# A change to a kernel

A Trainium2 kernel in raw Bass. Each change is traced through the code before it is run; then its result is given, and at the end why.

## The inputs

From the reference program:

~~~python
D_MODEL = 1024
BATCH = 1
SEQ = 512
DEPTH = 2
GRID_W = 64
CTX_LEN = 256
N_EVEN = (DEPTH + 1) // 2
N_ODD = DEPTH // 2
EPS = 1e-6
ML_HEADS = 4
ML_DK = 64
ML_DV = 128
ML_CHUNK = 64
SC_WIDTH = D_MODEL // 2
CONV_K = 3
HYB_SIZES = (ML_HEADS * ML_DK, ML_HEADS * ML_DK, ML_HEADS * ML_DV, ML_HEADS * ML_DV, 4 * ML_HEADS, SC_WIDTH, SC_WIDTH, SC_WIDTH)
HYB_IN = sum(HYB_SIZES)
HYB_OUT = ML_HEADS * ML_DV + SC_WIDTH
ATT_HEADS = 16
KV_HEADS = 4
HEAD_DIM = 64
ATT_IN = (ATT_HEADS + 2 * KV_HEADS) * HEAD_DIM
Q_BLOCK = 128
ROPE_THETA = 10000.0
MLP_HIDDEN = 4 * D_MODEL
MEM_LEN = 256
ROPE_THETA_2 = 500000.0
MLA_HEADS = 8
MLA_NOPE = 64
MLA_ROPE = 32
MLA_V = 64
MLA_Q_LORA = 384
MLA_KV_LORA = 256
DIFF_HEADS = 8
DIFF_D = 64
DIFF_ROT = DIFF_D // 4
MEM_HEADS = 4
MEM_HD = 128
N_BRANCH = 3
D_FF = 4 * D_MODEL
DEEPNORM_ALPHA = (2 * DEPTH) ** 0.25
DEEPNORM_BETA = (8 * DEPTH) ** -0.25
LN_EPS = 1e-5
MLA_OUT = MLA_HEADS * MLA_V
DIFF_QK = DIFF_HEADS * 2 * DIFF_D
def setup_inputs(seed=0):
    out = dict(first_inputs(seed))
    for name, value in second_inputs(seed + 1).items():
        if name != "x":
            out[name + "_2"] = value
    return out
def setup_inputs(seed=0):
    import zlib
    import numpy as np
    out = dict(_drawn_inputs(seed))
    spreads = {}
    factors = {'mlstm_norm_g': 5.931,
     'q_norm_g': 8.0,
     'k_norm_g': 8.0,
     'b_gate_2': 8.0,
     'mla_q_norm_2': 8.0,
     'mla_kv_norm_2': 8.0,
     'mla_w_uq_2': 3.527,
     'diff_lambda_2': 5.394,
     'diff_subln_2': 8.0}
    for name, (base, spread) in spreads.items():
        noise = np.random.default_rng([zlib.crc32(name.encode()), seed]).standard_normal(out[name].shape)
        drawn = base * np.exp(spread * noise) if base else spread * noise
        out[name] = __import__('jax').numpy.asarray(drawn.astype(out[name].dtype))
    for name, factor in factors.items():
        out[name] = (out[name] * factor).astype(out[name].dtype)
    return out
~~~

## The kernel

This version passes the check below. Parts that the changes do not touch are left out, as marked.

~~~python
from contextlib import ExitStack, contextmanager
import concourse.bass as bass
from concourse import mybir
F32, F32R, I32 = mybir.dt.float32, mybir.dt.float32r, mybir.dt.int32
ACT, ALU, AXX = mybir.ActivationFunctionType, mybir.AluOpType, mybir.AxisListType.X
P = 128
D, KT = 1024, 8
CTX, SEQ = 256, 512
TOK = CTX + SEQ
HALF = TOK // 2
X0 = CTX
EPS, LN_EPS = 1e-6, 1e-5
# ... lines 13 to 18 left out
WORDS = 1024
# ... lines 20 to 22 left out
class Count:
    def __init__(self, credit=0):
        self.base, self.k = credit, 0
    def next(self, n=1):
        self.k += n
        return self.base + self.k
# ... lines 29 to 34 stand in the diff
        self.at, self.count, self.uses = 0, Count(), [Count() for _ in range(4)]
    def take(self, pe):
        b = self.at % 4
        self.at += 1
        pe.wait_ge(self.free[b], self.uses[b].next())
        return b
    def look(self, eng):
        b = self.at % 4
        self.at += 1
        eng.wait_ge(self.done, self.count.next())
        return b
    def skip(self, n=1):
        self.at += n
        self.count.next(n)
@contextmanager
def repeat(eng, trips, tiles, n_tiles, counts=(), chain=None):
    shape = ((1, n_tiles),) if isinstance(n_tiles, int) else n_tiles
    if tiles.free is None:
        pairs = [(tiles.count, sum(t * n for t, n in shape))]
    else:
        pairs = [(tiles.uses[b], sum(t * ((n - b + 3) // 4) for t, n in shape)) for b in range(4)]
    pairs += list(counts)
    if chain:
        pairs.append((chain[1], chain[2]))
    starts = [(c.base, c.k) for c, _ in pairs]
    tiles.at = 0
    eng.sem_inc(tiles.entered, 1)
    with eng.Fori(0, trips) as i:
        for (c, s), (b, k) in zip(pairs, starts):
            c.base, c.k = b + k + i * s, 0
        yield i
        if chain:
            eng.wait_ge(chain[0], chain[1].base + chain[1].k)
            assert chain[1].k < chain[2], chain[1].k
            eng.sem_inc(chain[0], chain[2] - chain[1].k)
            chain[1].k = chain[2]
        for c, s in pairs:
            assert c.k == s, (c.k, s, [x is c for x, _ in pairs].index(True), len(pairs))
    tiles.at = 0
    for (c, s), (b, k) in zip(pairs, starts):
        c.base, c.k = b, k + trips * s
def build(nc, a, out, n_blocks, extra):
    with ExitStack() as ctx:
        def sb(name, shape, dt=F32):
            return ctx.enter_context(nc.sbuf_tensor(name, shape, dt))
        def sem(name):
            return ctx.enter_context(nc.semaphore(name))
        psum = ctx.enter_context(nc.psum_tensor("psum", [P, 8, 512], F32))
        X = sb("X", [P, KT, TOK])
        Hh, Hl = sb("Hh", [P, KT, TOK], F32R), sb("Hl", [P, KT, TOK], F32R)
        Gh, Gl = sb("Gh", [P, KT, TOK], F32R), sb("Gl", [P, KT, TOK], F32R)
        raw = sb("raw", [P, 2, WORDS])
        Wh, Wl = sb("Wh", [P, 2, WORDS], F32R), sb("Wl", [P, 2, WORDS], F32R)
        M = sb("M", [P, 4096])
        hand = sb("hand", [P, 2, 512])
        Ph, Pl = sb("Ph", [P, 2, 512], F32R), sb("Pl", [P, 2, 512], F32R)
        Qh, Ql = sb("Qh", [P, 512], F32R), sb("Ql", [P, 512], F32R)
        Kh, Kl = sb("Kh", [P, TOK], F32R), sb("Kl", [P, TOK], F32R)
        Vh, Vl = sb("Vh", [P, 6, P], F32R), sb("Vl", [P, 6, P], F32R)
        diag = sb("diag", [P, 4, P], F32R)
        S0, S1 = sb("S0", [P, 512]), sb("S1", [P, 512])
        tab = sb("tab", [P, 4 * SEQ])
        const = sb("const", [P, CONST_COLS])
        ident, ones, bones, rot0, rot1, rot2 = (const[:, i * P:(i + 1) * P] for i in range(6))
        groups_to_rows = const[:, 6 * P:6 * P + 2]
        onesr = sb("onesr", [P, P], F32R)
        vec = sb("vec", [P, NVEC])
        lvec = sb("lvec", [P, NLVEC])
        mod = sb("mod", [P, 12, KT, 2])
        sc = sb("sc", [P, 64])
        acol = sb("acol", [P, 2, 6, 4])
# ... lines 106 to 111 stand in the diff
        arow = M[:, 3328:4096]
        w_landed = [sem("w_landed0"), sem("w_landed1")]
        w_high, w_low = sem("w_high"), sem("w_low")
        tile_done = sem("tile_done")
        bank_free = [sem(f"bank_free{b}") for b in range(4)]
        acc_done, acc_free = sem("acc_done"), sem("acc_free")
        handed, hand_free = sem("handed"), sem("hand_free")
        v_chain, a_chain = sem("v_chain"), sem("a_chain")
        for_pe, for_act = sem("for_pe"), sem("for_act")
        loaded, layer_loaded, stored = sem("loaded"), sem("layer_loaded"), sem("stored")
        masks_loaded = sem("masks_loaded")
        ada_landed = [sem(f"ada_landed{s}") for s in range(4)]
        stage_landed = [sem(f"stage_landed{s}") for s in range(ADA_SLOTS)]
# ... lines 125 to 130 stand in the diff
        pe_program(nc, block, names, n_blocks)
        @block.sync
        def _(sp):
            sp.dma_start(const[:], a["const"]).then_inc(loaded, 16)
            sp.dma_start(vec[:], a["vec"]).then_inc(loaded, 16)
            for dst, src in ((X[:, :, 0:CTX], a["ctxT"].rearrange("(k p) t -> p k t", p=P)),
                             (X[:, :, X0:TOK], a["xT"].rearrange("(k p) t -> p k t", p=P))):
                sp.dma_start(dst, src).then_inc(loaded, 16)
# ... lines 139 to 143 left out
            for s in range(2):
                sp.dma_start(raw[:, s], a["wstream"][s, :, :]).then_inc(w_landed[s], 16)
            sp.wait_ge(*ada_read[ADA_FIRST - 1])
            sp.dma_start(M[:, 3072:3328], a["masks"]).then_inc(masks_loaded, 16)
            def load_weights(i, s):
                sp.wait_ge(w_low, 2 * i + s + 1)
                sp.dma_start(raw[:, s], a["wstream"][2 * i + s, :, :]).then_inc(w_landed[s], 16)
            staged = ADA_FIRST
            for n in range(2, 28):
                while staged < ADA_BLOCKS and staged - ADA_FIRST - ADA_SLOTS < 4 * (n - 2):
# ... lines 154 to 156 left out
                    sp.dma_start(stage[:, s], a["ada"][staged, :, :]).then_inc(stage_landed[s], 16)
# ... lines 158 to 164 left out
            sp.dma_start(out.rearrange("(k p) t -> p k t", p=P), X[:, :, X0:TOK]).then_inc(stored, 16)
            sp.wait_ge(stored, 16)
        @block.gpsimd
        def _(pool):
            pool.sem_inc(w_low, 2)
            with pool.Fori(0, n_blocks // 2) as i:
                for s in range(2):
# ... lines 172 to 175 left out
                    last.then_inc(w_low, 1)
        act_program(nc, block, names, n_blocks, extra)
        dve_program(nc, block, names, a, out)
VEC, LVEC = {}, {}
for table, items in ((VEC, (("cc", 16), ("ada_b", 96), ("n1g", 16), ("n2g", 16), ("gate_b", 4), ("mg", 4), ("conv_w", 12),
# ... lines 181 to 183 left out
    at = 0
# ... lines 185 to 189 left out
def parts_of(t0, n):
    for p0, pn, c in PARTS:
        lo, hi = max(t0, p0), min(t0 + n, p0 + pn)
        if lo < hi:
            yield lo, hi, c
ML_KEYS = {0: ((0, "f"), (1, "fb"), (0, "b")), 1: tuple((kt, "fb") for kt in range(6))}
def ml_range(group, kt, d):
    n = SEQ if group else CTX
    j = kt - 2 if group else kt
# ... lines 199 to 206 stand in the diff
PI_BELOW = 3.1415925
ROUND = 1.5 * 2 ** 23
def act_program(nc, block, v, n_blocks, extra):
    X, M, hand, raw, Wh, psum, vec, lvec, sc, tab = (v[n] for n in ("X", "M", "hand", "raw", "Wh", "psum", "vec", "lvec", "sc", "tab"))
    S0, S1, D32 = v["S0"], v["S1"], v["D32"]
    handed, hand_free, a_chain, for_act = v["handed"], v["hand_free"], v["a_chain"], v["for_act"]
    @block.scalar
    def _(act):
        tiles = Tiles(v["tile_done"], v["loops_entered"])
        blocks, landed = [0], [Count(), Count()]
        slots, given, wants, own = [0], Count(), Count(), Count()
        p_slot, pv = [0], Count()
        def next_weights():
            s = blocks[0] % 2
            blocks[0] += 1
            act.wait_ge(v["w_landed"][s], landed[s].next(16))
            act.activation(Wh[:, s], raw[:, s], ACT.Copy).then_inc(v["w_high"], 1)
        def give(src, func, n, p=slice(0, P), pieces=None, **kw):
            s = slots[0] % 2
            slots[0] += 1
            act.wait_ge(hand_free, given.next())
            if pieces is None:
                pieces = ((slice(0, n), src, kw),)
            for cols, one, k in pieces:
                last = act.activation(hand[p, s, cols], one, func, **k)
# ... lines 232 to 241 stand in the diff
            next_weights()
            return b
        def used_beside_ada(n, point):
            for _ in range(n):
                b = tiles.look(act)
# ... lines 247 to 254 left out
        def norm(segs, mean=False, squared=False):
            if mean:
                from_bank(tiles.look(act), segs[0][1], ACT.Copy, scale=1.0 / D)
            if not squared:
                act.wait_ge(for_act, wants.next())
# ... lines 260 to 262 left out
        def shifted_rms(segs, layer, which):
            shift = 0 if which == 0 else 3
            for i, (t0, n, k) in enumerate((t0, n, k) for t0, n in segs for k in range(KT)):
                act.wait_ge(for_act, wants.next())
# ... lines 267 to 269 left out
                last.then_inc(handed, 1)
        def shifted_layer_norm(bcol, to_h):
            for k in range(KT):
                act.wait_ge(for_act, wants.next())
# ... lines 274 to 276 left out
                act.activation(X[:, k, X0:TOK], T, ACT.Identity, bias=bias).then_inc(handed, 1)
# ... lines 278 to 287 left out
        def attend(nk, keys_per, scale, ahead=None):
            tiles.skip(4 * keys_per)
            if ahead:
                ahead()
            for kt in range(nk):
                b = tiles.look(act)
                act.wait_ge(v["acc_done"], pv.next())
                ps = p_slot[0] % 2
                p_slot[0] += 1
                act.activation(v["Ph"][:, ps], psum[:, b, :], ACT.Exp, scale=scale)
                act.activation(psum[:, b, :], psum[:, b, :], ACT.Exp, scale=scale).then_inc(handed, 1)
        def sums(*copies):
            act.wait_ge(v["acc_done"], pv.base + (pv.k + 2))
            for dst, src in copies:
                last = act.activation(S0[dst, :], src, ACT.Copy)
            last.then_inc(handed, 1)
# ... lines 304 to 314 left out
        norm(ALL_SEGS, squared=True)
# ... lines 316 to 327 left out
        for h in range(ML_HEADS):
            point = used_beside_ada(2, point)
            point = used_beside_ada(2, point)
            for group, n in ((0, CTX), (1, SEQ)):
# ... lines 332 to 348 left out
                act.wait_ge(for_act, wants.next())
# ... lines 350 to 368 left out
        act.wait_ge(for_act, wants.next())
# ... lines 370 to 389 left out
        act.wait_ge(for_act, wants.next())
        act.dma_start(M[:, 0:512].bitcast(I32), v["a"]["pos"]).then_inc(v["layer_loaded"], 16)
        for j in range(2):
            for t in (2 * j + 1, 2 * j):
                act.wait_ge(for_act, wants.next())
                act.activation(tab[:, t * 512:(t + 1) * 512], S0[:], ACT.Sin).then_inc(v["sines"], 1)
        act.wait_ge(for_act, wants.next())
# ... lines 397 to 409 stand in the diff
            bs = []
            for j in range(2 if paired else 1):
                b = used()
                from_bank(b, SEQ, ACT.Sigmoid, bias=lvec[:, LVEC["b_gate"] + i * KT + m + j:LVEC["b_gate"] + i * KT + m + j + 1])
# ... lines 414 to 417 left out
    for _ in range(6):
# ... lines 419 to 421 left out
        from_bank(tiles.look(act), SEQ, ACT.Sqrt, scale=1.0 / n, bias=sc[:, 60:61])
    with loop(4, 24, 2, 0, 0, 8):
        for _ in range(2):
            used(3)
            tiles.skip(1)
# ... lines 427 to 455 stand in the diff
            used()
            used()
            used()
            attend(2, 1, 128 ** -0.5)
    branch(2, True)
    for m in range(KT):
        used()
    norm(X_SEGS, mean=True)
    shifted_layer_norm(LVEC["ln1_b"], True)
# ... lines 465 to 470 stand in the diff
    psum, S0, S1, M, tab, diag, onesr = (v[n] for n in ("psum", "S0", "S1", "M", "tab", "diag", "onesr"))
    ones, bones, ident, rot0, rot1, rot2 = (v[n] for n in ("ones", "bones", "ident", "rot0", "rot1", "rot2"))
    @block.tensor
    def _(pe):
        tiles = Tiles(v["tile_done"], v["loops_entered"], v["bank_free"])
        n_block, low, ready, acc = [0], Count(2), Count(), Count()
        p_slot = [0]
        def weights(width=P):
            s = n_block[0] % 2
# ... lines 480 to 487 stand in the diff
            pe.matmul(dst, a[0], b[0], start=first, stop=False)
            pe.matmul(dst, a[0], b[1], start=False, stop=False)
            return pe.matmul(dst, a[1], b[0], start=False, stop=last)
        def project(w, cols, act, t0, n, per_k=None, ks=range(KT), m=P):
            b = tiles.take(pe)
            for k in ks:
                if per_k:
                    wait_ready(per_k)
                mm = mm3(psum[0:m, b, 0:n], (w[0][:, k, cols], w[1][:, k, cols]),
                         (act[0][:, k, t0:t0 + n], act[1][:, k, t0:t0 + n]), k == ks[0], k == ks[-1])
            mm.then_inc(v["tile_done"], 1)
        def project_tokens(w, cols, act_tile, token_tiles, ks=range(KT)):
            b = tiles.take(pe)
            n = cols.stop - cols.start
            for i, tt in enumerate(token_tiles):
                for k in ks:
                    mm = mm3(psum[:, b, i * n:(i + 1) * n], (act_tile(0, k, tt), act_tile(1, k, tt)),
                             (w[0][:, k, cols], w[1][:, k, cols]), k == ks[0], k == ks[-1])
            mm.then_inc(v["tile_done"], 1)
        def exact(dst_rows, n, lhsT, rhs):
            b = tiles.take(pe)
            pe.matmul(psum[0:dst_rows, b, 0:n], lhsT, rhs, start=True, stop=True).then_inc(v["tile_done"], 1)
        H, G = (Hh, Hl), (Gh, Gl)
# ... lines 511 to 528 left out
        def attend(rows, nk, keys_per, accs, wait_acc=True, ahead=None):
            width = nk * P // keys_per
            for qb in range(4):
                for c in range(keys_per):
                    b = tiles.take(pe)
                    pe.matmul(psum[:, b, 0:width], Qh[rows, qb * P:(qb + 1) * P], Kh[rows, c * width:(c + 1) * width],
                              start=True, stop=True).then_inc(v["tile_done"], 1)
# ... lines 536 to 538 left out
            def scores(kt):
                b = tiles.take(pe)
                keys = slice(kt * P, (kt + 1) * P)
                mm3(psum[:, b, :], (Kh[rows, keys], Kl[rows, keys]), (Qh[rows, :], Ql[rows, :]), True, False)
                pe.matmul(psum[:, b, :], onesr[:], diag[:].rearrange("p b q -> p (b q)"), start=False,
                          stop=True).then_inc(v["tile_done"], 1)
# ... lines 545 to 588 left out
                    mm.then_inc(v["tile_done"], 1)
# ... lines 590 to 596 left out
            mm.then_inc(v["tile_done"], 1)
# ... lines 598 to 616 left out
            mm.then_inc(v["tile_done"], 1)
# ... lines 618 to 640 left out
                def values(kt, d, count):
                    wait_ready()
                    s = p_slot[0] % 2
                    p_slot[0] += 1
                    j = "fb".index(d)
                    lo, hi, _ = ml_range(group, kt, d)
                    c, first, last = slice(lo, hi), d not in started, count
                    started.add(d)
                    mm3(psum[:, 4 + j, c], (Vh[:, kt, :], Vl[:, kt, :]), (Ph[:, s, c], Pl[:, s, c]), first, last)
                    pe.matmul(psum[:, 6 + j, c], onesr[:], Ph[:, s, c], start=first, stop=False)
                    pe.matmul(psum[:, 6 + j, c], onesr[:], Pl[:, s, c], start=False, stop=last).then_inc(v["acc_done"], 1)
# ... lines 652 to 657 left out
                            True, True).then_inc(v["tile_done"], 1)
# ... lines 659 to 707 left out
        for m in range(KT):
            w = weights()
            project(w, slice(0, P), G, X0, SEQ)
        stats(X_SEGS)
# ... lines 712 to 718 stand in the diff
            for m in range(6):
                w = weights()
                project(w, slice(0, P), H, X0, SEQ)
            wait_ready()
            exact(96, SEQ, rot1[0:96, 0:96], S0[0:96, :])
# ... lines 724 to 729 left out
            with loop(4, 24, 2, 2 * 7, 1):
                for e in range(2):
# ... lines 732 to 736 left out
                    for k in range(3):
                        mm = mm3(psum[0:96, b, :], (uq[0][:, k], uq[1][:, k]), cq[k], k == 0, k == 2)
                    mm.then_inc(v["tile_done"], 1)
                    b = tiles.take(pe)
                    out = psum[:, b, :].rearrange("p (a t) -> p a t", a=2)
                    for k in range(2):
                        mm = mm3(out, (ukv[0][:, k], ukv[1][:, k]), ckv[k], k == 0, k == 1)
                    mm.then_inc(v["tile_done"], 1)
                    project_tokens(ukv, slice(64, 128),
                                   lambda part, k, tt: H[part][:, 2 * k + tt // 2, (tt % 2) * P:(tt % 2 + 1) * P],
                                   range(4), range(2))
                    wait_ready()
                    exact(96, SEQ, rot1[0:96, 0:96], S0[0:96, :])
# ... lines 750 to 781 stand in the diff
                    w = weights()
                    project(w, slice(0, P), H, X0, SEQ)
                    w = weights()
                    project(w, slice(0, P), G, 0, CTX)
# ... lines 786 to 789 left out
            branch(2, (weights, project, wait_ready), H, G, True)
            for m in range(KT):
                w = weights()
                project(w, slice(0, P), G, X0, SEQ, per_k=1 if m == 0 else 0)
            stats(X_SEGS, mean=True)
# ... lines 795 to 800 stand in the diff
        for _ in range(2 if paired else 1):
            project(weights(), slice(0, P), H, X0, SEQ)
        if m == 0:
            wait_ready()
# ... lines 805 to 810 left out
def dve_program(nc, block, v, a, out):
    X, M, tab, hand, psum, S0, S1 = (v[n] for n in ("X", "M", "tab", "hand", "psum", "S0", "S1"))
    Hh, Hl, Gh, Gl, Kh, Kl, Qh, Ql, Vh, Vl, Ph, Pl = (v[n] for n in ("Hh", "Hl", "Gh", "Gl", "Kh", "Kl", "Qh", "Ql", "Vh", "Vl", "Ph", "Pl"))
    vec, lvec, mod, sc, ident, ones, diag, acol = (v[n] for n in ("vec", "lvec", "mod", "sc", "ident", "ones", "diag", "acol"))
    D32, selh, masks, arow = v["D32"], v["selh"], v["masks"], v["arow"]
    chain_sem = v["v_chain"]
    @block.vector
    def _(dve):
        tiles = Tiles(v["tile_done"], v["loops_entered"])
        chain, took, pv = Count(), Count(), Count()
        slot, p_slot = [0], [0]
        A = sc[:, 0:16]
        def do(ins):
            ins.then_inc(chain_sem, 1)
            dve.wait_ge(chain_sem, chain.next())
        def tt(dst, x, y, op):
            do(dve.tensor_tensor(dst, x, y, op))
        def ts(dst, x, s0, op0, s1=None, op1=None):
            do(dve.tensor_scalar(dst, x, s0, s1, op0, op1) if op1 else dve.tensor_scalar(dst, x, s0, None, op0))
        def stt(dst, x, s, y, op0, op1):
            do(dve.scalar_tensor_tensor(out=dst, in0=x, scalar=s, in1=y, op0=op0, op1=op1))
        def cp(dst, x):
            do(dve.tensor_copy(dst, x))
        def split(hi, lo, x):
            cp(hi, x)
            tt(lo, x, hi.bitcast(F32), ALU.subtract)
        def split_to(hi, lo, x):
            ts(hi, x, 1.0, ALU.mult)
            tt(lo, x, hi.bitcast(F32), ALU.subtract)
        def take(n, p=slice(0, P)):
            dve.wait_ge(v["handed"], took.next())
            s = slot[0] % 2
            slot[0] += 1
            return hand[p, s, 0:n]
        def give_back():
            dve.sem_inc(v["hand_free"], 1)
        def look():
            b = tiles.look(dve)
            return b
        def free(b):
            dve.sem_inc(v["bank_free"][b], 1)
        def for_pe():
# ... lines 853 to 860 stand in the diff
        def bank_rstd(dst, n):
            b = look()
            rstd_of(dst, n)
            free(b)
# ... lines 865 to 875 left out
        def rms(segs, layer, which, summed=False):
            shift, scale = (0, 1) if which == 0 else (3, 4)
            T = (tab[:, 0:SEQ], tab[:, SEQ:2 * SEQ])
# ... lines 879 to 886 left out
            for j, (t0, n) in enumerate(segs):
                for k in range(KT + 1):
# ... lines 889 to 893 left out
                    if k > 0:
                        dve.wait_ge(v["handed"], took.next())
# ... lines 896 to 899 left out
        def layer_norm(gcol, bcol, to_h):
# ... lines 901 to 921 left out
            T = lambda k: M[:, k * SEQ:(k + 1) * SEQ]
# ... lines 923 to 967 left out
        def attend(nk, keys_per, ahead=None):
# ... lines 969 to 1000 left out
        def reciprocal_sums():
            dve.wait_ge(v["handed"], took.next())
            do(dve.reciprocal(S0[:], S0[:]))
# ... lines 1004 to 1007 left out
            dve.sem_inc(v["acc_free"], 1)
# ... lines 1009 to 1012 left out
        def values(b, dst, n_tiles, width):
            split(Vh[:, dst:dst + n_tiles, 0:width], Vl[:, dst:dst + n_tiles, 0:width],
                  psum[:, b, 0:n_tiles * width].rearrange("p (a d) -> p a d", d=width))
            free(b)
        dve.wait_ge(v["loaded"], 64)
        dve.sem_inc(v["acc_done"], 2)
        dve.sem_inc(v["acc_free"], 1)
# ... lines 1020 to 1094 left out
        for h in range(ML_HEADS):
# ... lines 1096 to 1112 left out
            for group, g0, n in ((0, 0, CTX), (1, X0, SEQ)):
# ... lines 1114 to 1132 left out
                T = tab[:, 0:n]
# ... lines 1134 to 1146 left out
                dve.sem_inc(v["acc_free"], 1)
# ... lines 1148 to 1203 left out
        with loop(4, 68, 30, 24, links=544) as g:
# ... lines 1205 to 1270 left out
        for_act()
        dve.wait_ge(v["layer_loaded"], 48)
        for k in range(KT):
            half = M[:, k * CTX:(k + 1) * CTX]
# ... lines 1275 to 1281 stand in the diff
                tt(sc[0:64, 16 + j:17 + j], lvec[0:64, lam + 2 * j:lam + 2 * j + 1], lvec[0:64, lam + 2 * j + 1:lam + 2 * j + 2], ALU.mult)
            for_pe()
            b = look()
            neg_lam, gain = sc[:, 18:19], sc[:, 19:20]
# ... lines 1286 to 1314 left out
            T, R = M[:, 5 * SEQ:6 * SEQ], (M[:, 6 * SEQ:7 * SEQ], M[:, 7 * SEQ:8 * SEQ])
# ... lines 1316 to 1347 left out
            def branch(n, paired):
                for_pe()
                step = 2 if paired else 1
                for m in range(0, KT, step):
                    gates = [look() for _ in range(step)]
                    for j in range(step):
                        b = look()
                        dst = M[:, (m + j) * SEQ:(m + j + 1) * SEQ]
                        if n == 0:
                            tt(dst, psum[:, b, :], take(SEQ), ALU.mult)
                        else:
                            tt(S0[:], psum[:, b, :], take(SEQ), ALU.mult)
                            tt(dst, dst, S0[:], ALU.add)
                        give_back()
# ... lines 1362 to 1416 stand in the diff
                    b = look()
                    split(Qh[:], Ql[:], psum[:, b, :])
                    free(b)
                    b = look()
# ... lines 1421 to 1428 left out
                    dve.sem_inc(v["acc_free"], 1)
# ... lines 1430 to 1437 left out
                free(b)
            layer_norm(LVEC["ln1_g"], LVEC["ln1_b"], True)
            ts(X[:, :, X0:TOK], X[:, :, X0:TOK], ALPHA, ALU.mult)
            mlp(X_SEGS, None)
# ... lines 1442 to 1447 stand in the diff
def weight_blocks(w):
    import numpy as np
    def block(m, cols, rows=slice(None), width=P):
        part = m[rows, cols:cols + width]
# ... lines 1452 to 1456 left out
    def mlp(w1, w2):
# ... lines 1458 to 1596 left out
~~~

## The check

Each version is built for the chip and then run in the instruction-level simulator with its race detector on. The run must end, and the outputs must be finite and agree with the reference within bounds. A version can fail by a data race, a semaphore race, a deadlock, NaN or inf, wrong values, a read of memory that it has not written, or a refusal by the build. The simulator fills memory that was never written with NaN and refuses most reads of bytes that still belong to an earlier tile.

## Change 1, to the kernel above

~~~diff
--- before.py
+++ after.py
@@ -29,6 +29,20 @@
 def ada_tiles(point):
     q = ADA_FIRST // 2 + point
     return (point > 0 and q - 1 < ADA_BLOCKS // 2) + (q < ADA_BLOCKS // 2)
+class DiffCounts:
+    def __init__(self):
+        self.scored, self.exps_done, self.maxima_ready, self.combined = Count(), Count(), Count(), Count()
+        self.high_done, self.low_ready, self.raw_done, self.turned_ready = Count(), Count(), Count(), Count()
+        self.operands_ready, self.values_ready = Count(), Count()
+        self.output_done, self.roots_done, self.diag_ready, self.scaled = Count(), Count(), Count(), Count()
+    def per_layer(self, engine):
+        if engine == "pe":
+            return [(self.exps_done, 32), (self.combined, 32), (self.low_ready, 8), (self.raw_done, 24),
+                    (self.operands_ready, 8), (self.values_ready, 8), (self.output_done, 8), (self.diag_ready, 8)]
+        if engine == "act":
+            return [(self.maxima_ready, 32), (self.turned_ready, 16), (self.scaled, 8)]
+        return [(self.scored, 64), (self.exps_done, 32), (self.high_done, 64), (self.raw_done, 24),
+                (self.output_done, 8), (self.roots_done, 8)]
 class Tiles:
     def __init__(self, done, entered, free=None):
         self.done, self.entered, self.free = done, entered, free
@@ -106,6 +120,7 @@
         silu = sb("silu", [P, KT, 32])
         ada_sum = sb("ada_sum", [P, 2, 2 * P])
         stage = sb("stage", [P, ADA_SLOTS, WORDS])
+        soft = sb("soft", [P, 12])
         D32 = tab[:, 1280:1536].rearrange("p (d t) -> p d t", d=2)
         selh = tab[:, 1536:1664]
         masks = M[:, 3072:3328].rearrange("p (d t) -> p d t", d=2)
@@ -125,6 +140,10 @@
         ada_used, ada_summed = sem("ada_used"), sem("ada_summed")
         x_final, loops_entered = sem("x_final"), sem("loops_entered")
         layer_used, rows_done, sines = sem("layer_used"), sem("rows_done"), sem("sines")
+        scored, exps_done, maxima_ready, combined = sem("scored"), sem("exps_done"), sem("maxima_ready"), sem("combined")
+        high_done, low_ready, raw_done, turned_ready = sem("high_done"), sem("low_ready"), sem("raw_done"), sem("turned_ready")
+        operands_ready, values_ready = sem("operands_ready"), sem("values_ready")
+        output_done, roots_done, diag_ready, scaled = sem("output_done"), sem("roots_done"), sem("diag_ready"), sem("scaled")
         block = ctx.enter_context(nc.Block())
         ada_read = []
         names = dict(locals())
@@ -199,8 +218,9 @@
     if j < 0:
         return 0, n, None
     return (P * j, n, P * j) if d == "f" else (0, P * (j + 1), P * j)
-SECOND_READY = 13 + 4 * 14 + 1 + 8 * 12 + 1 + 1 + 2 * 8 + 1 + KT + 2 + 8 + 4 * 8 + 2
-SECOND_TILES = ((1, 10), (4, 24), (1, 39), (3, 44), (1, 37), (2, 18), (1, 26), (4, 16), (1, 2))
+DIFF_TILES = 6 + 8 * 13 - 2 - 6 + 2
+SECOND_READY = 13 + 4 * 14 + 1 + 1 + 2 * 8 + 1 + KT + 2 + 8 + 4 * 8 + 2
+SECOND_TILES = ((1, 10), (4, 24), (1, 16 + DIFF_TILES + 16), (2, 18), (1, 26), (4, 16), (1, 2))
 MASKED = -1.0e30
 TWO_PI = 6.283185307179586
 TWO_PI_PARTS = (6.28125, 0.0019350051879882812, 3.019916050561733e-07)
@@ -232,10 +252,10 @@
             last.then_inc(handed, 1)
         def from_bank(b, n, func, p=slice(0, P), **kw):
             give(psum[p, b, 0:n], func, n, p, **kw)
-        def loop(trips, n_tiles, n_blocks, n_hand, n_wants, n_pv=0):
+        def loop(trips, n_tiles, n_blocks, n_hand, n_wants, n_pv=0, more=()):
             assert n_blocks % 2 == 0 and n_hand % 2 == 0
             counts = [(landed[0], 8 * n_blocks), (landed[1], 8 * n_blocks), (given, n_hand), (wants, n_wants), (pv, n_pv)]
-            return repeat(act, trips, tiles, n_tiles, counts)
+            return repeat(act, trips, tiles, n_tiles, counts + list(more))
         def used(n=1):
             for _ in range(n):
                 b = tiles.look(act)
@@ -397,13 +417,17 @@
         act.dma_start(M[:, 0:2048].rearrange("p (k t) -> p k t", t=CTX),
                       v["a"]["memT"].rearrange("(k p) t -> p k t", p=P)).then_inc(v["layer_loaded"], 16)
         act.wait_ge(v["layer_loaded"], 48)
-        with loop(2, SECOND_TILES, 162, 192 - 104, 2 + 2 * KT + 7, 104) as l:
+        act.sem_inc(v["exps_done"], 2)
+        diff_counts = DiffCounts()
+        with loop(2, SECOND_TILES, 162, 192 - 104 - 8, 2 + 2 * KT, 40, diff_counts.per_layer("act")) as l:
             act.wait_ge(v["layer_used"], 1 + l)
             act.dma_start(lvec[:], v["a"]["lvec"][l, :, :]).then_inc(v["layer_loaded"], 16)
             act.wait_ge(v["layer_loaded"], 64 + 16 * l)
-            second_act(act, v, tiles, used, give, from_bank, loop, norm, mlp, attend, sums, shifted_layer_norm, wants)
+            second_act(act, v, tiles, used, give, from_bank, loop, norm, mlp, attend, sums, shifted_layer_norm, wants,
+                       next_weights, diff_counts)
         last_weights()
-def second_act(act, v, tiles, used, give, from_bank, loop, norm, mlp, attend, sums, shifted_layer_norm, wants):
+def second_act(act, v, tiles, used, give, from_bank, loop, norm, mlp, attend, sums, shifted_layer_norm, wants,
+               next_weights, diff_counts):
     lvec, sc, psum = v["lvec"], v["sc"], v["psum"]
     def branch(i, paired):
         for m in range(0, KT, 2 if paired else 1):
@@ -427,29 +451,7 @@
             attend(4, 1, 96 ** -0.5)
         sums((slice(0, 64), psum[64:128, 4, :]), (slice(64, 128), psum[64:128, 5, :]))
     branch(0, True)
-    def sub_norm():
-        from_bank(tiles.look(act), SEQ, ACT.Sqrt, scale=1.0 / 128, bias=sc[:, 61:62])
-    def diff_head(first=False, last=False):
-        def ahead(c):
-            if c == 0 and not first:
-                sub_norm()
-            if not last:
-                used()
-            if c == 0 and not first:
-                act.wait_ge(v["for_act"], wants.next())
-        used()
-        tiles.skip(2)
-        for c in range(2):
-            attend(4, 1, 64 ** -0.5, lambda: ahead(c))
-        sums((slice(0, 64), psum[0:64, 5, :]), (slice(64, 128), psum[64:128, 7, :]))
-    used()
-    used()
-    diff_head(first=True)
-    with loop(3, 44, 6, 2, 2, 16):
-        for _ in range(2):
-            diff_head()
-    diff_head(last=True)
-    sub_norm()
+    diff_act(act, v, tiles, next_weights, diff_counts)
     branch(1, False)
     with loop(2, 18, 6, 0, 0, 4):
         for _ in range(2):
@@ -465,6 +467,82 @@
     mlp(X_SEGS)
     norm(X_SEGS, mean=True)
     shifted_layer_norm(LVEC["ln2_b"], False)
+def diff_act(act, v, tiles, next_weights, counts):
+    psum, X, stage, soft, S0, S1 = (v[n] for n in ("psum", "X", "stage", "soft", "S0", "S1"))
+    Hh, Gh, Kh, Qh, Vh = (v[n] for n in ("Hh", "Gh", "Kh", "Qh", "Vh"))
+    def halves(x):
+        return x.rearrange("p (a t) -> p a t", t=CTX)
+    def exps(n):
+        s, j = n % 3, n % 2
+        act.wait_ge(v["maxima_ready"], counts.maxima_ready.next())
+        for c in range(2):
+            last = act.activation(stage[:, s, c * SEQ:(c + 1) * SEQ], psum[:, 4 + 2 * j + c, :], ACT.Exp,
+                                  bias=soft[:, 4 * j + c:4 * j + c + 1], accum_out=soft[:, 4 * j + 2 + c:4 * j + 3 + c])
+        last.then_inc(v["exps_done"], 1)
+    def take_raw(c, scale=1.0):
+        b = tiles.look(act)
+        act.activation(X[:, 2 * c:2 * c + 2, 0:CTX], halves(psum[:, b, :]), ACT.Copy, scale=scale).then_inc(v["raw_done"], 1)
+        next_weights()
+    def high_weights(qt):
+        b = tiles.look(act)
+        act.activation(Hh[:, qt // 2:KT:2, qt % 2 * P:(qt % 2 + 1) * P], psum[:, b, :].rearrange("p (a q) -> p a q", q=P),
+                       ACT.Copy).then_inc(v["high_done"], 1)
+    def high_turned(c):
+        act.wait_ge(v["turned_ready"], counts.turned_ready.next())
+        act.activation(halves((Qh[:], Kh[:, 0:SEQ])[c]), X[:, 2 * c:2 * c + 2, 0:CTX], ACT.Copy).then_inc(v["high_done"], 1)
+    def high_values(b):
+        act.activation(Vh[:, 0:4, :], psum[:, b, :].rearrange("p (a d) -> p a d", d=P), ACT.Copy).then_inc(v["high_done"], 1)
+    def output():
+        b = tiles.look(act)
+        act.activation(S0[:], psum[:, b, :], ACT.Copy)
+        act.activation(S1[:], psum[:, b, :], ACT.Square).then_inc(v["output_done"], 1)
+    def roots():
+        b = tiles.look(act)
+        act.activation(soft[:, 8:12], psum[:, b, 0:4], ACT.Sqrt, scale=1.0 / P, bias=v["sc"][:, 61:62]).then_inc(v["roots_done"], 1)
+    def high_output(head):
+        act.wait_ge(v["scaled"], counts.scaled.next())
+        act.activation(Gh[:, head, X0:TOK], S0[:], ACT.Copy).then_inc(v["high_done"], 1)
+    take_raw(0, 64 ** -0.5)
+    take_raw(1)
+    tiles.skip(2)
+    high_turned(0)
+    take_raw(3)
+    high_turned(1)
+    high_values(tiles.look(act))
+    for h in range(8):
+        more, before = h < 7, h > 0
+        exps(4 * h)
+        exps(4 * h + 1)
+        if more:
+            take_raw(0, 64 ** -0.5)
+        if before:
+            roots()
+        high_weights(0)
+        exps(4 * h + 2)
+        if more:
+            take_raw(1)
+        if before:
+            tiles.skip(1)
+        high_weights(1)
+        if before:
+            high_output(h - 1)
+        exps(4 * h + 3)
+        if more:
+            tiles.skip(2)
+        high_weights(2)
+        if more:
+            high_turned(0)
+            take_raw(3)
+            high_turned(1)
+        high_weights(3)
+        if more:
+            b = tiles.look(act)
+        output()
+        if more:
+            high_values(b)
+    roots()
+    tiles.skip(1)
+    high_output(7)
 def pe_program(nc, block, v, n_blocks):
     Hh, Hl, Gh, Gl, Wh, Wl = (v[n] for n in ("Hh", "Hl", "Gh", "Gl", "Wh", "Wl"))
     Ph, Pl, Qh, Ql, Kh, Kl, Vh, Vl = (v[n] for n in ("Ph", "Pl", "Qh", "Ql", "Kh", "Kl", "Vh", "Vl"))
@@ -480,8 +558,8 @@
             n_block[0] += 1
             pe.wait_ge(v["w_low"], low.next())
             return tuple(w[:, s].rearrange("p (k m) -> p k m", m=width) for w in (Wh, Wl))
-        def loop(trips, n_tiles, n_blocks, n_ready, n_acc=0):
-            return repeat(pe, trips, tiles, n_tiles, [(low, n_blocks), (ready, n_ready), (acc, n_acc)])
+        def loop(trips, n_tiles, n_blocks, n_ready, n_acc=0, more=()):
+            return repeat(pe, trips, tiles, n_tiles, [(low, n_blocks), (ready, n_ready), (acc, n_acc)] + list(more))
         def wait_ready(n=1):
             pe.wait_ge(v["for_pe"], ready.next(n))
         def mm3(dst, a, b, first, last):
@@ -712,7 +790,8 @@
         wait_ready(KT)
         mlp(X_SEGS)
         wait_ready()
-        with loop(2, SECOND_TILES, 162, SECOND_READY, 4 + 8 + 4):
+        diff_counts = DiffCounts()
+        with loop(2, SECOND_TILES, 162, SECOND_READY, 4 + 4, diff_counts.per_layer("pe")):
             wait_ready()
             exact(P, 2, ones[0:64, :], v["sc"][0:64, 16:18])
             wait_ready(KT)
@@ -750,32 +829,7 @@
                     wait_ready()
                     attend(slice(0, 96), 4, 1, (4 + e,), e == 0)
             branch(0, (weights, project, wait_ready), H, G, True)
-            def diff_project():
-                w = weights()
-                project(w, slice(0, P), H, X0, SEQ)
-            def diff_head(first=False, last=False):
-                def ahead(c):
-                    if c == 0 and not first:
-                        exact(P, SEQ, ones, S1[:])
-                    if not last:
-                        diff_project()
-                w = weights()
-                project_tokens(w, slice(0, P), lambda part, k, tt: H[part][:, k, X0 + tt * P:X0 + (tt + 1) * P], range(4))
-                for c in range(2):
-                    exact(P, SEQ, rot2, v["X"][:, 2 * c:2 * c + 2, 0:CTX])
-                wait_ready(1 if first else 2)
-                for c in range(2):
-                    attend(slice(64 * c, 64 * c + 64), 4, 1, (4 + 2 * c, 5 + 2 * c), c == 0, lambda: ahead(c))
-            diff_project()
-            diff_project()
-            wait_ready()
-            diff_head(first=True)
-            with loop(3, 44, 6, 24, 2):
-                for _ in range(2):
-                    diff_head()
-            diff_head(last=True)
-            wait_ready()
-            exact(P, SEQ, ones, S1[:])
+            diff_pe(pe, v, tiles, weights, project, mm3, exact, diff_counts)
             branch(1, (weights, project, wait_ready), H, G, False)
             with loop(2, 18, 6, 2 * 4, 2):
                 for _ in range(2):
@@ -795,6 +849,88 @@
             wait_ready(KT)
             mlp(X_SEGS)
             stats(X_SEGS, mean=True)
+def diff_pe(pe, v, tiles, weights, project, mm3, exact, counts):
+    psum, X, stage, S1, hand = (v[n] for n in ("psum", "X", "stage", "S1", "hand"))
+    Hh, Hl, Qh, Ql, Kh, Kl, Vh, Vl = (v[n] for n in ("Hh", "Hl", "Qh", "Ql", "Kh", "Kl", "Vh", "Vl"))
+    ones, ident, rot2 = v["ones"], v["ident"], v["rot2"]
+    def scores(n):
+        j, q = n % 2, slice(n % 4 * P, (n % 4 + 1) * P)
+        pe.wait_ge(v["exps_done"], counts.exps_done.next())
+        for i, (x, y) in enumerate(((Qh, Kh), (Qh, Kl), (Ql, Kh))):
+            for c in range(2):
+                rows = slice(64 * c, 64 * c + 64)
+                mm = pe.matmul(psum[:, 4 + 2 * j + c, :], x[rows, q], y[rows, 0:SEQ], start=i == 0, stop=i == 2)
+                if i == 2:
+                    mm.then_inc(v["scored"], 1)
+    def turned_weights(n):
+        b = tiles.take(pe)
+        pe.wait_ge(v["combined"], counts.combined.next())
+        for kt in range(4):
+            mm = pe.transpose(psum[:, b, kt * P:(kt + 1) * P], stage[:, n % 3, kt * P:(kt + 1) * P], ident)
+        mm.then_inc(v["tile_done"], 1)
+    def rotated(c):
+        pe.wait_ge(v["raw_done"], counts.raw_done.next())
+        exact(P, SEQ, rot2, X[:, 2 * c:2 * c + 2, 0:CTX])
+    def turned_values():
+        b = tiles.take(pe)
+        pe.wait_ge(v["raw_done"], counts.raw_done.next())
+        for tt in range(4):
+            mm = pe.transpose(psum[:, b, tt * P:(tt + 1) * P], X[:, 6 + tt // 2, tt % 2 * P:(tt % 2 + 1) * P], ident)
+        mm.then_inc(v["tile_done"], 1)
+    def output():
+        b = tiles.take(pe)
+        pe.wait_ge(v["values_ready"], counts.values_ready.next())
+        pe.wait_ge(v["low_ready"], counts.low_ready.next())
+        dst = psum[:, b, :].rearrange("p (a t) -> p a t", a=2)
+        for kt in range(4):
+            mm = mm3(dst, (Vh[:, kt, :], Vl[:, kt, :]), tuple(x[:, 2 * kt:2 * kt + 2, 0:CTX] for x in (Hh, Hl)), kt == 0, kt == 3)
+        mm.then_inc(v["tile_done"], 1)
+    def square_sums():
+        b = tiles.take(pe)
+        pe.wait_ge(v["output_done"], counts.output_done.next())
+        for qt in range(4):
+            mm = pe.matmul(psum[:, b, qt:qt + 1], S1[:, qt * P:(qt + 1) * P], ones[:, 0:1], start=True, stop=True)
+        mm.then_inc(v["tile_done"], 1)
+    def spread_roots():
+        pe.wait_ge(v["diag_ready"], counts.diag_ready.next())
+        exact(P, SEQ, ones, hand[:, 0, :])
+    def next_projection():
+        project(weights(), slice(0, P), (Hh, Hl), X0, SEQ)
+    next_projection()
+    next_projection()
+    rotated(0)
+    rotated(1)
+    next_projection()
+    turned_values()
+    for h in range(8):
+        more, before = h < 7, h > 0
+        pe.wait_ge(v["operands_ready"], counts.operands_ready.next())
+        scores(4 * h)
+        scores(4 * h + 1)
+        if more:
+            next_projection()
+        if before:
+            square_sums()
+        turned_weights(4 * h)
+        scores(4 * h + 2)
+        if more:
+            next_projection()
+        if before:
+            spread_roots()
+        turned_weights(4 * h + 1)
+        scores(4 * h + 3)
+        if more:
+            rotated(0)
+            rotated(1)
+        turned_weights(4 * h + 2)
+        if more:
+            next_projection()
+        turned_weights(4 * h + 3)
+        if more:
+            turned_values()
+        output()
+    square_sums()
+    spread_roots()
 def branch(i, tools, H, G, paired):
     weights, project, wait_ready = tools
     for m in range(0, KT, 2 if paired else 1):
@@ -853,8 +989,8 @@
             dve.sem_inc(v["for_pe"], 1)
         def for_act():
             dve.sem_inc(v["for_act"], 1)
-        def loop(trips, n_tiles, n_hand, n_pv=0, links=512):
-            return repeat(dve, trips, tiles, n_tiles, [(took, n_hand), (pv, n_pv)], (chain_sem, chain, links))
+        def loop(trips, n_tiles, n_hand, n_pv=0, links=512, more=()):
+            return repeat(dve, trips, tiles, n_tiles, [(took, n_hand), (pv, n_pv)] + list(more), (chain_sem, chain, links))
         def rstd_of(dst, n, p=slice(0, P)):
             do(dve.reciprocal(dst, take(n, p)))
             give_back()
@@ -1275,7 +1411,9 @@
             split(Gh[:, k, 0:CTX], Gl[:, k, 0:CTX], half)
         for_pe()
         dve.sem_inc(v["layer_used"], 1)
-        with loop(2, SECOND_TILES, 192 + 4 + 8 + 2 * KT, 8 * 4 + 16 * 4 + 4 * 2, links=8192) as l:
+        diff_counts = DiffCounts()
+        diff_counts.exps_done = Count(2)
+        with loop(2, SECOND_TILES, 192 + 4 + 2 * KT - 72, 8 * 4 + 4 * 2, links=8192, more=diff_counts.per_layer("dve")) as l:
             dve.wait_ge(v["layer_loaded"], 64 + 16 * l)
             lam = LVEC["lam"]
             for j in range(2):
@@ -1362,55 +1500,7 @@
                         free(b)
                         free(gates[j])
             branch(0, True)
-            *raw, turned = (X[:, 2 * c:2 * c + 2, 0:CTX] for c in range(3))
-            halves = lambda x: x.rearrange("p (a t) -> p a t", t=CTX)
-            def take_raw(c):
-                b = look()
-                cp(raw[c], halves(psum[:, b, :]))
-                free(b)
-            def sub_norm(head):
-                bank_rstd(S1[:], SEQ)
-                stt(S0[:], S0[:], gain, S1[:], ALU.mult, ALU.mult)
-                split_to(Gh[:, head, X0:TOK], Gl[:, head, X0:TOK], S0[:])
-            def diff_head(before=None, last=False):
-                def ahead(c):
-                    if c == 0 and before is not None:
-                        sub_norm(before)
-                        for_act()
-                    if not last:
-                        take_raw(c)
-                values(look(), 0, 4, P)
-                for c, (hi, lo) in enumerate(((Qh[:], Ql[:]), (Kh[:, 0:SEQ], Kl[:, 0:SEQ]))):
-                    b = look()
-                    tt(turned, halves(psum[:, b, :]), halves(sinD), ALU.mult)
-                    free(b)
-                    tt(raw[c], raw[c], halves(cosD), ALU.mult)
-                    tt(raw[c], raw[c], turned, ALU.add)
-                    split(halves(hi), halves(lo), raw[c])
-                for_pe()
-                for c in range(2):
-                    attend(4, 1, lambda: ahead(c))
-                reciprocal_sums()
-                ts(S0[64:128, :], S0[64:128, :], neg_lam[64:128, :], ALU.mult)
-                for r in (0, 64):
-                    rows = slice(r, r + 64)
-                    tt(S1[rows, :], psum[rows, 4, :], S0[0:64, :], ALU.mult)
-                for r in (0, 64):
-                    rows = slice(r, r + 64)
-                    tt(hand[rows, slot[0] % 2, :], psum[rows, 6, :], S0[64:128, :], ALU.mult)
-                dve.sem_inc(v["acc_free"], 1)
-                tt(S0[:], S1[:], hand[:, slot[0] % 2, :], ALU.add)
-                tt(S1[:], S0[:], S0[:], ALU.mult)
-                for_pe()
-            take_raw(0)
-            take_raw(1)
-            for_pe()
-            diff_head()
-            with loop(3, 44, 20, 16) as i:
-                for e in range(2):
-                    diff_head(2 * i + e)
-            diff_head(KT - 2, last=True)
-            sub_norm(KT - 1)
+            diff_dve(dve, v, look, free, do, tt, ts, stt, (sinD, cosD), neg_lam, gain, diff_counts)
             branch(1, False)
             with loop(2, 18, 4, 4) as i:
                 for e in range(2):
@@ -1442,6 +1532,126 @@
             layer_norm(LVEC["ln2_g"], LVEC["ln2_b"], False)
             dve.sem_inc(v["layer_used"], 1)
         finish()
+def diff_dve(dve, v, look, free, do, tt, ts, stt, tables, neg_lam, gain, counts):
+    psum, X, stage, soft, S0, ident = (v[n] for n in ("psum", "X", "stage", "soft", "S0", "ident"))
+    Hh, Hl, Gh, Gl, Kh, Kl, Qh, Ql, Vh, Vl = (v[n] for n in ("Hh", "Hl", "Gh", "Gl", "Kh", "Kl", "Qh", "Ql", "Vh", "Vl"))
+    def halves(x):
+        return x.rearrange("p (a t) -> p a t", t=CTX)
+    sinD, cosD = (halves(x) for x in tables)
+    turned = X[:, 4:6, 0:CTX]
+    diag = v["hand"][:, 0, :].rearrange("p (b q) -> p b q", q=P)
+    def maxima(n):
+        j = n % 2
+        dve.wait_ge(v["scored"], counts.scored.next(2))
+        dve.tensor_reduce(soft[:, 4 * j:4 * j + 2], psum[:, 4 + 2 * j:6 + 2 * j, :], AXX, ALU.max,
+                          negate=True).then_inc(v["maxima_ready"], 1)
+    def combine(n):
+        s, j = n % 3, n % 2
+        dve.wait_ge(v["exps_done"], counts.exps_done.next())
+        over = soft[:, 4 * j + 2:4 * j + 4]
+        do(dve.reciprocal(over, over))
+        tt(over[:, 1:2], over[:, 1:2], neg_lam, ALU.mult)
+        first, second = stage[:, s, 0:SEQ], stage[:, s, SEQ:2 * SEQ]
+        ts(first, first, over[:, 0:1], ALU.mult)
+        dve.scalar_tensor_tensor(out=first, in0=second, scalar=over[:, 1:2], in1=first, op0=ALU.mult,
+                                 op1=ALU.add).then_inc(v["combined"], 1)
+    def high():
+        dve.wait_ge(v["high_done"], counts.high_done.next())
+    def low_weights(qt, b):
+        high()
+        at = (slice(None), slice(qt // 2, KT, 2), slice(qt % 2 * P, (qt % 2 + 1) * P))
+        tt(Hl[at], psum[:, b, :].rearrange("p (a q) -> p a q", q=P), Hh[at].bitcast(F32), ALU.subtract)
+        free(b)
+        if qt == 3:
+            dve.sem_inc(v["low_ready"], 1)
+    def raw_taken(b):
+        dve.wait_ge(v["raw_done"], counts.raw_done.next())
+        free(b)
+    def rotate(c, b):
+        raw = X[:, 2 * c:2 * c + 2, 0:CTX]
+        tt(turned, halves(psum[:, b, :]), sinD, ALU.mult)
+        free(b)
+        tt(raw, raw, cosD, ALU.mult)
+        tt(raw, raw, turned, ALU.add)
+        dve.sem_inc(v["turned_ready"], 1)
+    def low_turned(c):
+        high()
+        hi, lo = ((Qh[:], Ql[:]), (Kh[:, 0:SEQ], Kl[:, 0:SEQ]))[c]
+        tt(halves(lo), X[:, 2 * c:2 * c + 2, 0:CTX], halves(hi).bitcast(F32), ALU.subtract)
+    def low_values(b):
+        high()
+        tt(Vl[:, 0:4, :], psum[:, b, :].rearrange("p (a d) -> p a d", d=P), Vh[:, 0:4, :].bitcast(F32), ALU.subtract)
+        free(b)
+        dve.sem_inc(v["values_ready"], 1)
+    def diag_of_roots(b):
+        dve.wait_ge(v["roots_done"], counts.roots_done.next())
+        free(b)
+        roots = soft[:, 8:12]
+        do(dve.reciprocal(roots, roots))
+        dve.tensor_tensor(diag, ident.unsqueeze(1).broadcast_to([P, 4, P]), roots.unsqueeze(2).broadcast_to([P, 4, P]),
+                          ALU.mult).then_inc(v["diag_ready"], 1)
+    def scale_output(b):
+        stt(S0[:], S0[:], gain, psum[:, b, :], ALU.mult, ALU.mult)
+        free(b)
+        dve.sem_inc(v["scaled"], 1)
+    def low_output(head):
+        high()
+        tt(Gl[:, head, X0:TOK], S0[:], Gh[:, head, X0:TOK].bitcast(F32), ALU.subtract)
+    def operands_complete():
+        dve.sem_inc(v["operands_ready"], 1)
+    raw_taken(look())
+    raw_taken(look())
+    rotate(0, look())
+    low_turned(0)
+    rotate(1, look())
+    raw_taken(look())
+    low_turned(1)
+    operands_complete()
+    low_values(look())
+    for h in range(8):
+        more, before = h < 7, h > 0
+        maxima(4 * h)
+        maxima(4 * h + 1)
+        combine(4 * h)
+        combine(4 * h + 1)
+        if more:
+            raw_taken(look())
+        if before:
+            diag_of_roots(look())
+        low_weights(0, look())
+        maxima(4 * h + 2)
+        if more:
+            raw_taken(look())
+        combine(4 * h + 2)
+        if before:
+            scale_output(look())
+        low_weights(1, look())
+        maxima(4 * h + 3)
+        if more:
+            query, key = look(), look()
+            rotate(0, query)
+        if before:
+            low_output(h - 1)
+        low_weights(2, look())
+        if more:
+            rotate(1, key)
+            low_turned(0)
+        combine(4 * h + 3)
+        if more:
+            raw_taken(look())
+            low_turned(1)
+            operands_complete()
+        low_weights(3, look())
+        if more:
+            values = look()
+        b = look()
+        dve.wait_ge(v["output_done"], counts.output_done.next())
+        free(b)
+        if more:
+            low_values(values)
+    diag_of_roots(look())
+    scale_output(look())
+    low_output(7)
 def columns(x):
     import numpy as np
     return np.ascontiguousarray(x).reshape(-1, P).T
~~~

### Trace

1. Hunks in order.
 - `DiffCounts` adds 14 counters and `per_layer` totals.
 - `soft` is [P, 12]; 14 semaphores are added.
 - `DIFF_TILES`, `SECOND_READY` and `SECOND_TILES` change.
 - The ACT, PE and DVE loops take `more`, with new totals; ACT adds `sem_inc(exps_done, 2)`.
 - `diff_head` and `sub_norm` leave all three engines.
 - `diff_act`, `diff_pe` and `diff_dve` enter. They use PSUM banks 0-3 by tiles and 4-7 for scores, `stage` slots 0-2, X[:, 0:8, 0:CTX], Hh/Hl columns 0:256, Q, K, V, S0, S1, `hand[:, 0]` and Gh/Gl.

2. Tile totals. PE prologue: 3 projections + 2 `rotated` + 1 `turned_values` = 6. A middle head: 3 projections, 2 rotations, 1 values, 4 weights, 1 output, 2 norm tiles = 13. Head 0 lacks 2, head 7 lacks 6, and the tail adds 2, so the sum is 104 = `DIFF_TILES`. The segment 16+104+16 = 136 equals the PE takes, 34 per bank. The old 39+132+37 = 208 belonged to the old scheme.

3. Do the three engines walk tiles in one order? PE middle head: proj, squares, tw0, proj, spread, tw1, rot0, rot1, tw2, proj, tw3, values, output. ACT: take_raw, roots, hw0, take_raw, skip 1, hw1, skip 2, hw2, take_raw, hw3, look, output. DVE: raw_taken, diag, lw0, raw_taken, scale, lw1, query, key, lw2, raw_taken, lw3, values, b. All 13 line up; heads 0 and 7 drop the same entries.

4. Counter totals.
 - PE: exps_done 32, combined 32, low_ready 8, raw_done 3+7·3 = 24, and 8 for each of the rest.
 - ACT: maxima 32, turned 2+14 = 16, scaled 8.
 - DVE: scored 2·32 = 64; high_done 32+16+8+8 = 64; raw_done 24; output_done 8; roots_done 8.
 Each equals `per_layer`, so the assert `c.k == s` holds.

5. Removed totals. PE ready: 1+11+72+12+1 = 97, the removed `8 * 12 + 1`. PE acc loses 8 (16 to 8). ACT pv loses 16·4 = 64 (104 to 40), wants lose 7, gives lose 8. DVE took loses 64+8+8 = 80 (220 to 140), pv loses 64. Hand-slot parity is unchanged on both sides. Weight blocks were 2+8·3-2 = 24; 24 `take_raw` calls still do `next_weights`, each after its projection's look, so Wh is not replaced under PE.

6. Credit. ACT adds 2 to `exps_done`. `scores(2)` waits for 3, that is, exps(0). DVE starts from `Count(2)`, so combine(0) also waits for 3. In layer 1 `scores(0)` waits for 33 against 34 reached. Consistent.

7. `high_done` is one semaphore for several kinds of write. ACT order in a head: hw0, hw1, output(h-1), hw2, turned0, turned1, hw3, values. DVE `high()` order: lw0, lw1, low_output, lw2, turned0, turned1, lw3, values. They match, and only ACT increments it.

8. Score banks. `scores(n)` writes banks 4+2j and 5+2j, one row half per bank, so the two row tiles never share a bank. `maxima` waits for both `scored` increments, `exps` waits for `maxima_ready`, and `scores(n+2)` waits for exps(n). PE, DVE and ACT take turns. Are older accumulator reads finished? `operands_ready` comes after DVE's MLA work, including its waits on ACT's sums. That closes entry without `acc_free`.

9. `stage` and `soft`. The final `scalar_tensor_tensor` of combine(n) carries only `combined`, with no chain wait. Can exps(n+2) replace its scalar, or exps(n+3) its slot? `combined` releases `turned_weights(n)`, whose tile ACT looks at in `high_weights(n)`; that precedes exps(n+2) for every n mod 4, e.g. hw0 before exps(4h+2) and hw3 before exps(4h+5). The slot order follows too. Slot 2 needs `ADA_SLOTS` of at least 3; that constant is not printed.

10. Operand buffers. Qh is rewritten by `high_turned(0)` after exps(4h+3), which follows all reads in scores(4h+3). X[0:2] is rewritten by ACT only after exps of the next head, whose maxima DVE issues after both `low_turned` calls with chain waits. Vh is rewritten after ACT looked at the output tile. Hh columns 0:256 likewise. `project` reads only X0:TOK of H.

11. S0 and S1. `output()` overwrites S0 after the output tile, which needed `low_ready`, sent by DVE after `low_output(h-1)`. S1 was read by PE for the tile ACT looks at in `roots`. The first activation in `output()` has no increment; the same-engine Square after it has. ScalarE is a strict FIFO per the Trainium skill's PSUM page, and DVE reads S0 only after later ACT increments.

12. `hand[:, 0]`: all gives of branch(0) were taken before. Its rewrite by DVE follows a look past `spread_roots`. Branch(1)'s ACT give follows a later tile of PE. Closed.

13. PSUM sharing within tiles: DVE reads a weight or value bank only after `high_done`, and frees raw, roots and output banks after ACT's increment. The rotation bank is DVE's alone.

14. Deadlock, by bank. Head 0: a0 and a1 reuse the two rotation banks, freed by `rotate`; a2 reuses the V bank after `raw_taken`; a3 reuses the values bank after `low_values`; a8 needs query's bank, freed by `rotate(0)` before combine(3); a9 needs key's, freed by `rotate(1)`. Head 1: tw0 needs the old values bank, freed before maxima(4); tw1 needs the squares bank, freed by `diag_of_roots`; tw2 needs the spread bank, freed by `scale_output`. ACT's `high_output` waits for `scaled`, which needs exps(4h+2) and combine only, already past. No cycle appears.

15. Values. `high_weights(qt)` writes planes qt//2+2·kt, columns (qt%2)·128; `output` reads planes 2kt, 2kt+1, giving queries 0-511 in order. The softmax parts are scaled by 1/sum0 and -lambda/sum1. The query's scale 64^-0.5 moves into `take_raw(0)`, and rotation is linear. V comes as features by tokens and is transposed per 128 tokens. Ones times diag spreads 1/root per query. `neg_lam` is now read on all rows; its writer is left out, but the producing `exact(P, 2, ...)` covers 128 rows.

16. Legality. `soft` grows 48 bytes a partition; `NVEC`, `NLVEC`, `CONST_COLS` and `ADA_SLOTS` are unseen, so no total can be formed. The maxima read has one PSUM input over two banks; scalar_tensor_tensor in `scale_output` has one PSUM input. fp32 transposes write fp32. No DVE pair starts in different quadrants. `accum_out`, `negate` and the broadcast forms rest on the builder; the Trainium skill does not give their argument forms.

17. Weighing: counts, orders and bank turns all close. The riskiest access is ACT's exps rewriting `stage` and `soft` after an unchained DVE instruction, closed by `combined`, the transpose tile and ACT's look. What remains is unseen space, `ADA_SLOTS` and register demand from the added counters. The forecast is a pass.

Verdict before the run: it passes the check (chance of passing: 79 in 100).

### Result

The version passed the check. It also gave the right result on a Trainium2 chip.

## Why change 1 passed

A near version read memory that it had not written, or went out of bounds:

~~~text
RuntimeError: Attempt to read data for sbuf tensor soft (id: 38) accessed memory that's partially uninitialized
~~~

From that version to this one:

~~~diff
--- before.py
+++ after.py
@@ -1413,4 +1413,5 @@
         dve.sem_inc(v["layer_used"], 1)
         diff_counts = DiffCounts()
+        diff_counts.exps_done = Count(2)
         with loop(2, SECOND_TILES, 192 + 4 + 2 * KT - 72, 8 * 4 + 4 * 2, links=8192, more=diff_counts.per_layer("dve")) as l:
             dve.wait_ge(v["layer_loaded"], 64 + 16 * l)
~~~

`exps_done` is one semaphore with two readers that need different offsets. ACT opens with `act.sem_inc(v["exps_done"], 2)`, so PE's `scores(0)` and `scores(1)` can fill both pairs of score banks at once, and `scores(2)` waits for 3, which only `exps(0)` supplies. On DVE, `combine(n)` must wait for the exponentials of its own n. `diff_counts.exps_done = Count(2)` makes the wait of `combine(0)` 3 as well, and `repeat` carries that base on: in layer 1 the wait is 35, against 34 reached before that layer's first `exps`.

The near version lacks only this line. There `combine(0)` waits for 1 and `combine(1)` for 2, and the credit can meet both. In layer 0 the only DVE writes to `soft` before them are those of the `maxima` calls, and those write `soft[:, 4 * j:4 * j + 2]`. `combine` then takes `over = soft[:, 4 * j + 2:4 * j + 4]`, the columns that ACT fills through `accum_out`. The message names `soft` as partially uninitialized; the reader is likely `do(dve.reciprocal(over, over))`, since the message names no instruction. The rule comes from the code and the message: where a semaphore starts with credit, a wait that means the real event must include that credit in its value, here by starting the counter with it.

The trace in hindsight. The forecast was right. Step 6 decided it: it took the credit of 2, DVE's `Count(2)`, the wait for 3 and layer 1's 33 against 34. Step 17 named a different access as riskiest, the rewrite of `stage` and `soft` guarded in step 9.

Step 14 is false where it says `scaled` "needs exps(4h+2) and combine only". `scale_output` also looks at the `spread_roots` tile, which needs `diag_ready`, hence `roots_done` and `square_sums`. That chain does not depend on `high_output(h-1)` either, so no cycle follows. Step 1 is loose as well: `diff_head` leaves all three engines, but `sub_norm` stood only on ACT and DVE; PE had a bare `exact(P, SEQ, ones, S1[:])` in its place.

Steps 8, 9, 15 and 16 rested partly on left-out lines: the MLA waits, `ADA_SLOTS`, the writer of `neg_lam`, and the space constants. The result settles that the build accepts the space and operand forms, and that the counts end without deadlock.

To carry over. When a semaphore is given starting credit for one waiter, work out the first wait value of every other engine on it, and check that this value needs the real producer's increment before the first read.
